# Expert phase: ordering of the first weight loads against the first row gather, and the Pool sequence around the indirect row DMAs

A Trainium2 kernel in raw Bass, reviewed for correctness before it was run.

## The reference

~~~python
import math
import jax
import jax.numpy as jnp
from jax import lax
import numpy as np
D_MODEL = 1024
BATCH = 1
SEQ = 1024
DEPTH = 1
DN_HEAD_DIM = 64
DN_WIDTH = D_MODEL // 4
DN_HEADS = DN_WIDTH // DN_HEAD_DIM
DN_CONV = 4
DN_CHUNK = 64
AT_HEAD_DIM = 64
AT_WIDTH = D_MODEL // 2
AT_HEADS = AT_WIDTH // AT_HEAD_DIM
WINDOWS = ((128, 1), (512, 4), (2048, 16))
AT_BLOCK = 128
N_BUCKETS = 32
MAX_DISTANCE = 2048
CV_WIDTH = D_MODEL // 4
CV_KERNEL = 31
MIX_WIDTH = DN_WIDTH + AT_WIDTH + CV_WIDTH
N_IN = 4 * DN_WIDTH + 2 * DN_HEADS + 3 * AT_WIDTH + 2 * CV_WIDTH
N_GROUPS = 4
EXPERTS_PER_GROUP = 8
N_EXPERTS = N_GROUPS * EXPERTS_PER_GROUP
TOP_K = 2
D_EXPERT = D_MODEL // 2
MOE_BLOCK = 128
NEG_INF = -1e30
EPS = 1e-6
kernel_name = 'hymba_style_deltanet_dilated_conformer_hmoe'
def _rms_norm(x, g):
    xf = x.astype(jnp.float32)
    return (xf * lax.rsqrt(jnp.mean(xf * xf, axis=-1, keepdims=True) + EPS) * g).astype(x.dtype)
def _layer_norm(x, g, b):
    xf = x.astype(jnp.float32)
    mu = jnp.mean(xf, axis=-1, keepdims=True)
    var = jnp.mean(jnp.square(xf - mu), axis=-1, keepdims=True)
    return ((xf - mu) * lax.rsqrt(var + EPS) * g + b).astype(x.dtype)
def _l2norm(x):
    return x * lax.rsqrt(jnp.sum(x * x, axis=-1, keepdims=True) + EPS)
def _causal_depthwise_conv(x, w):
    width, ch = w.shape
    return lax.conv_general_dilated(x, w[:, None, :], window_strides=(1,), padding=[(width - 1, 0)],
                                    dimension_numbers=('NWC', 'WIO', 'NWC'), feature_group_count=ch)
def _chunked_gated_delta_rule(q, k, v, g, beta):
    bsz, heads, seq, dk = q.shape
    dv = v.shape[-1]
    n = seq // DN_CHUNK
    q, k, v = (t.reshape(bsz, heads, n, DN_CHUNK, t.shape[-1]) for t in (q, k, v))
    g, beta = (t.reshape(bsz, heads, n, DN_CHUNK) for t in (g, beta))
    G = jnp.cumsum(g, axis=-1)
    idx = jnp.arange(DN_CHUNK)
    causal = idx[:, None] >= idx[None, :]
    strict = idx[:, None] > idx[None, :]
    decay = jnp.exp(jnp.where(causal, G[..., :, None] - G[..., None, :], -jnp.inf))
    kb = k * beta[..., None]
    a_mat = jnp.where(strict, jnp.einsum('bhnid,bhnjd->bhnij', kb, k) * decay, 0.0)
    eye = jnp.eye(DN_CHUNK, dtype=a_mat.dtype)
    t_mat = lax.linalg.triangular_solve(a_mat + eye, jnp.broadcast_to(eye, a_mat.shape),
                                        left_side=True, lower=True, unit_diagonal=True)
    e_g = jnp.exp(G)[..., None]
    w_mat = t_mat @ (kb * e_g)
    u_mat = t_mat @ (v * beta[..., None])
    qk = jnp.einsum('bhnid,bhnjd->bhnij', q, k) * decay
    q_dec = q * e_g
    k_dec = k * jnp.exp(G[..., -1:] - G)[..., None]
    g_last = jnp.exp(G[..., -1])[..., None, None]
    def step(state, xs):
        w_c, u_c, qk_c, qd_c, kd_c, gl_c = xs
        v_new = u_c - w_c @ state
        o_c = qd_c @ state + qk_c @ v_new
        state = state * gl_c + jnp.swapaxes(kd_c, -1, -2) @ v_new
        return state, o_c
    xs = tuple(jnp.moveaxis(t, 2, 0) for t in (w_mat, u_mat, qk, q_dec, k_dec, g_last))
    state0 = jnp.zeros((bsz, heads, dk, dv), q.dtype)
    _, o = lax.scan(step, state0, xs)
    return jnp.moveaxis(o, 0, 2).reshape(bsz, heads, seq, dv)
def _gated_deltanet(q, k, v, z, a, b, conv_w, a_log, dt_bias, out_norm):
    out_dtype = q.dtype
    bsz, seq, _ = q.shape
    qkv = jax.nn.silu(_causal_depthwise_conv(jnp.concatenate([q, k, v], axis=-1), conv_w))
    q, k, v = jnp.split(qkv, 3, axis=-1)
    def heads(t):
        return t.reshape(bsz, seq, DN_HEADS, DN_HEAD_DIM).transpose(0, 2, 1, 3).astype(jnp.float32)
    q, k, v = heads(q), heads(k), heads(v)
    q = _l2norm(q) * (DN_HEAD_DIM ** -0.5)
    k = _l2norm(k)
    beta = jnp.swapaxes(jax.nn.sigmoid(b.astype(jnp.float32)), 1, 2)
    g = -jnp.exp(a_log.astype(jnp.float32)) * jax.nn.softplus(a.astype(jnp.float32) + dt_bias.astype(jnp.float32))
    g = jnp.swapaxes(g, 1, 2)
    o = jnp.swapaxes(_chunked_gated_delta_rule(q, k, v, g, beta), 1, 2)
    zf = z.reshape(bsz, seq, DN_HEADS, DN_HEAD_DIM).astype(jnp.float32)
    o = _rms_norm(o, out_norm.astype(jnp.float32)) * jax.nn.silu(zf)
    return o.reshape(bsz, seq, DN_WIDTH).astype(out_dtype)
def _t5_bucket(dist):
    max_exact = N_BUCKETS // 2
    d = jnp.maximum(dist, 1).astype(jnp.float32)
    log_bucket = max_exact + (jnp.log(d / max_exact) / math.log(MAX_DISTANCE / max_exact)
                              * (N_BUCKETS - max_exact)).astype(jnp.int32)
    return jnp.where(dist < max_exact, dist, jnp.minimum(log_bucket, N_BUCKETS - 1))
def _dilated_band_attention(q, k, v, rel_bias, window, dilation):
    bsz, seq, heads, hd = q.shape
    n_back = window // dilation
    length = seq // dilation
    padded = -(-length // AT_BLOCK) * AT_BLOCK
    nb = padded // AT_BLOCK
    bs = bsz * dilation
    def strided(t):
        t = t.reshape(bsz, length, dilation, heads, hd).transpose(0, 2, 1, 3, 4)
        return t.reshape(bs, length, heads, hd)
    qs = jnp.pad(strided(q), ((0, 0), (0, padded - length), (0, 0), (0, 0))).reshape(bs, nb, AT_BLOCK, heads, hd)
    def band(t):
        t = jnp.pad(strided(t), ((0, 0), (AT_BLOCK, padded - length), (0, 0), (0, 0)))
        t = t.reshape(bs, nb + 1, AT_BLOCK, heads, hd)
        return jnp.concatenate([t[:, :-1], t[:, 1:]], axis=2)
    kb, vb = band(k), band(v)
    rel = jnp.arange(AT_BLOCK)[:, None] + AT_BLOCK - jnp.arange(2 * AT_BLOCK)[None, :]
    key_idx = (jnp.arange(nb)[:, None] - 1) * AT_BLOCK + jnp.arange(2 * AT_BLOCK)[None, :]
    valid = ((rel >= 0) & (rel <= n_back))[None] & (key_idx >= 0)[:, None, :]
    bias = rel_bias[_t5_bucket(dilation * jnp.clip(rel, 0, n_back))]
    scores = jnp.einsum('bnqhd,bnkhd->bnhqk', qs, kb) + jnp.transpose(bias, (2, 0, 1))
    scores = jnp.where(valid[None, :, None], scores, NEG_INF)
    m = jnp.max(scores, axis=-1, keepdims=True)
    p = jnp.exp(scores - m)
    s = jnp.sum(p, axis=-1)
    o = jnp.einsum('bnhqk,bnkhd->bnqhd', p, vb) / jnp.swapaxes(s, 2, 3)[..., None]
    lse = jnp.swapaxes(m[..., 0] + jnp.log(s), 2, 3)
    def unstrided(t):
        t = t.reshape(bsz, dilation, padded, *t.shape[3:])[:, :, :length]
        t = jnp.swapaxes(t, 1, 2)
        return t.reshape(bsz, seq, *t.shape[3:])
    return unstrided(o), unstrided(lse)
def _dilated_attention(q, k, v, q_norm, k_norm, rel_bias):
    out_dtype = q.dtype
    bsz, seq, _ = q.shape
    def heads(t):
        return t.reshape(bsz, seq, AT_HEADS, AT_HEAD_DIM)
    q = _rms_norm(heads(q), q_norm).astype(jnp.float32) * (AT_HEAD_DIM ** -0.5)
    k = _rms_norm(heads(k), k_norm).astype(jnp.float32)
    v = heads(v).astype(jnp.float32)
    table = rel_bias.astype(jnp.float32)
    outs, lses = [], []
    for window, dilation in WINDOWS:
        o_g, lse_g = _dilated_band_attention(q, k, v, table, window, dilation)
        outs.append(o_g)
        lses.append(lse_g)
    weights = jax.nn.softmax(jnp.stack(lses), axis=0)
    o = jnp.einsum('gbsh,gbshd->bshd', weights, jnp.stack(outs))
    return o.reshape(bsz, seq, AT_WIDTH).astype(out_dtype)
def _conformer_conv(u, dw, dw_b, ln_g, ln_b):
    a, gate = jnp.split(u, 2, axis=-1)
    y = a * jax.nn.sigmoid(gate)
    y = _causal_depthwise_conv(y, dw) + dw_b
    y = _layer_norm(y, ln_g, ln_b)
    return jax.nn.silu(y)
def _hierarchical_moe(h, rg_w, rg_b, re_w, re_b, w_gate, w_up, w_down):
    bsz, seq, d = h.shape
    xt = h.reshape(-1, d)
    n_tok = xt.shape[0]
    g_logits = (xt @ rg_w).astype(jnp.float32) + rg_b.astype(jnp.float32)
    g_sel = jnp.argmax(g_logits, axis=-1)
    p_group = jnp.take_along_axis(jax.nn.softmax(g_logits, axis=-1), g_sel[:, None], axis=-1)
    e_logits = ((xt @ re_w).astype(jnp.float32) + re_b.astype(jnp.float32)).reshape(n_tok, N_GROUPS, EXPERTS_PER_GROUP)
    e_logits = jnp.take_along_axis(e_logits, g_sel[:, None, None], axis=1)[:, 0]
    top_v, top_i = lax.top_k(e_logits, TOP_K)
    gate = p_group * jax.nn.softmax(top_v, axis=-1)
    expert_id = g_sel[:, None] * EXPERTS_PER_GROUP + top_i
    n_assign = n_tok * TOP_K
    flat_e = expert_id.reshape(-1)
    order = jnp.argsort(flat_e)
    sorted_e = flat_e[order]
    tok = order // TOP_K
    counts = jnp.bincount(flat_e, length=N_EXPERTS)
    padded = (counts + MOE_BLOCK - 1) // MOE_BLOCK * MOE_BLOCK
    pad_end = jnp.cumsum(padded)
    pad_start = pad_end - padded
    start = jnp.cumsum(counts) - counts
    dest = pad_start[sorted_e] + jnp.arange(n_assign) - start[sorted_e]
    n_blocks = n_assign // MOE_BLOCK + N_EXPERTS
    buf = jnp.zeros((n_blocks * MOE_BLOCK, d), xt.dtype).at[dest].set(xt[tok])
    block_expert = jnp.minimum(jnp.searchsorted(pad_end, jnp.arange(n_blocks) * MOE_BLOCK, side='right'), N_EXPERTS - 1)
    def expert_block(args):
        xb, e = args
        hb = jax.nn.silu(xb @ w_gate[e]) * (xb @ w_up[e])
        return hb @ w_down[e]
    yb = lax.map(expert_block, (buf.reshape(n_blocks, MOE_BLOCK, d), block_expert))
    y_sorted = yb.reshape(-1, d)[dest] * gate.reshape(-1)[order][:, None].astype(xt.dtype)
    out = jnp.zeros((n_tok, d), xt.dtype).at[tok].add(y_sorted)
    return out.reshape(bsz, seq, d)
def setup_inputs(seed: int = 0) -> dict:
    key = jax.random.key(seed)
    ks = jax.random.split(key, 24)
    L = DEPTH
    def nrm(k, shape, scale):
        return jax.random.normal(k, shape, jnp.float32) * scale
    dt = jnp.exp(jax.random.uniform(ks[5], (L, DN_HEADS), minval=math.log(1e-3), maxval=math.log(1e-1)))
    return {
        'x': nrm(ks[0], (BATCH, SEQ, D_MODEL), 1.0),
        'norm_mix': 1.0 + nrm(ks[1], (L, D_MODEL), 0.02),
        'w_in': nrm(ks[2], (L, D_MODEL, N_IN), D_MODEL ** -0.5),
        'dn_conv': nrm(ks[3], (L, DN_CONV, 3 * DN_WIDTH), DN_CONV ** -0.5),
        'dn_a_log': jnp.log(jax.random.uniform(ks[4], (L, DN_HEADS), minval=1.0, maxval=16.0)),
        'dn_dt_bias': dt + jnp.log(-jnp.expm1(-dt)),
        'dn_out_norm': 1.0 + nrm(ks[6], (L, DN_HEAD_DIM), 0.02),
        'at_q_norm': 1.0 + nrm(ks[7], (L, AT_HEAD_DIM), 0.02),
        'at_k_norm': 1.0 + nrm(ks[8], (L, AT_HEAD_DIM), 0.02),
        'rel_bias': nrm(ks[9], (N_BUCKETS, AT_HEADS), 0.5),
        'cv_dw': nrm(ks[10], (L, CV_KERNEL, CV_WIDTH), CV_KERNEL ** -0.5),
        'cv_dw_bias': nrm(ks[11], (L, CV_WIDTH), 0.02),
        'cv_ln_g': 1.0 + nrm(ks[12], (L, CV_WIDTH), 0.02),
        'cv_ln_b': nrm(ks[13], (L, CV_WIDTH), 0.02),
        'w_out': nrm(ks[14], (L, MIX_WIDTH, D_MODEL), MIX_WIDTH ** -0.5),
        'norm_ffn': 1.0 + nrm(ks[15], (L, D_MODEL), 0.02),
        'router_group_w': nrm(ks[16], (L, D_MODEL, N_GROUPS), D_MODEL ** -0.5),
        'router_group_b': nrm(ks[17], (L, N_GROUPS), 0.01),
        'router_expert_w': nrm(ks[18], (L, D_MODEL, N_EXPERTS), D_MODEL ** -0.5),
        'router_expert_b': nrm(ks[19], (L, N_EXPERTS), 0.01),
        'ex_gate': nrm(ks[20], (L, N_EXPERTS, D_MODEL, D_EXPERT), D_MODEL ** -0.5),
        'ex_up': nrm(ks[21], (L, N_EXPERTS, D_MODEL, D_EXPERT), D_MODEL ** -0.5),
        'ex_down': nrm(ks[22], (L, N_EXPERTS, D_EXPERT, D_MODEL), D_EXPERT ** -0.5),
    }
def reference(x, norm_mix, w_in, dn_conv, dn_a_log, dn_dt_bias, dn_out_norm, at_q_norm, at_k_norm,
              rel_bias, cv_dw, cv_dw_bias, cv_ln_g, cv_ln_b, w_out, norm_ffn, router_group_w,
              router_group_b, router_expert_w, router_expert_b, ex_gate, ex_up, ex_down):
    splits = [DN_WIDTH] * 4 + [DN_HEADS] * 2 + [AT_WIDTH] * 3 + [2 * CV_WIDTH]
    offsets = [int(o) for o in np.cumsum(splits)[:-1]]
    for layer in range(DEPTH):
        h = _rms_norm(x, norm_mix[layer])
        proj = h @ w_in[layer]
        dq, dk, dv, dz, da, db, aq, ak, av, cu = jnp.split(proj, offsets, axis=-1)
        y_dn = _gated_deltanet(dq, dk, dv, dz, da, db, dn_conv[layer], dn_a_log[layer],
                               dn_dt_bias[layer], dn_out_norm[layer])
        y_at = _dilated_attention(aq, ak, av, at_q_norm[layer], at_k_norm[layer], rel_bias)
        y_cv = _conformer_conv(cu, cv_dw[layer], cv_dw_bias[layer], cv_ln_g[layer], cv_ln_b[layer])
        mixed = jnp.concatenate([y_dn, y_at, y_cv], axis=-1).astype(x.dtype)
        x = x + mixed @ w_out[layer]
        h = _rms_norm(x, norm_ffn[layer])
        x = x + _hierarchical_moe(h, router_group_w[layer], router_group_b[layer], router_expert_w[layer],
                                  router_expert_b[layer], ex_gate[layer], ex_up[layer], ex_down[layer])
    return x
_drawn_inputs = setup_inputs
def setup_inputs(seed=0):
    import zlib
    import numpy as np
    out = dict(_drawn_inputs(seed))
    spreads = {}
    factors = {'dn_out_norm': 12.251,
     'at_q_norm': 8.0,
     'at_k_norm': 6.009,
     'cv_ln_g': 11.572,
     'cv_ln_b': 4.465,
     'router_group_b': 17.519,
     'router_expert_b': 12.344,
     'norm_ffn': 3.178}
    for name, (base, spread) in spreads.items():
        noise = np.random.default_rng([zlib.crc32(name.encode()), seed]).standard_normal(out[name].shape)
        drawn = base * np.exp(spread * noise) if base else spread * noise
        out[name] = jnp.asarray(drawn.astype(out[name].dtype))
    for name, factor in factors.items():
        out[name] = (out[name] * factor).astype(out[name].dtype)
    return out
~~~

## The kernel before

This version passed the check below.

Parts that the change does not touch are left out, as marked.

~~~python
import math
from contextlib import ExitStack
import numpy as np
import concourse.bass as bass
from concourse import mybir
F32 = mybir.dt.float32
U32 = mybir.dt.uint32
ALU = mybir.AluOpType
ACT = mybir.ActivationFunctionType
AX = mybir.AxisListType
P = 128
SEQ = 1024
D = 1024
TILES = SEQ // P
KC = D // P
EPS = 1e-6
NEG = -1e30
DN_HEADS, HD = 4, 64
DN_W = DN_HEADS * HD
DN_TAPS = 4
AT_HEADS = 8
AT_W = AT_HEADS * HD
CV_W = 256
CV_TAPS = 31
N_IN = 4 * DN_W + 2 * DN_HEADS + 3 * AT_W + 2 * CV_W
WINDOWS = ((128, 1), (512, 4), (2048, 16))
N_BUCKETS, MAX_DISTANCE = 32, 2048
GROUPS, PER_GROUP = 4, 8
EXPERTS = GROUPS * PER_GROUP
DE = D // 2
FC = DE // P
NREL = SEQ + P
LEVELS = 7
C_ID, C_TRI, C_ONE, C_NEG, C_LVL = 0, P, 2 * P, 3 * P, 4 * P
C_BD = C_LVL + LEVELS * P
C_IOTA = C_BD + P
C_E = C_IOTA + P
C_J = C_E + EXPERTS
C_TOK = C_J + 8
C_HALF = C_TOK + TILES
C_J128 = C_HALF + 8
C_THR = C_J128 + 8
C_EJ = C_THR + 8
NCONST = C_EJ + 256
HALF = P // 2
PASSES = ([("whole", 0, 0), ("whole", 1, 1), ("second", 0, 1), ("halves", 16, 17),
# ... lines 47 to 50 left out
NP = len(PASSES)
EXTRA = 18
SLOTS = NP + EXTRA
RANKED = EXPERTS + 4
# ... lines 55 to 57 left out
COLUMN = [pass_column(n) for n in range(NP)]
def weight_loads():
# ... lines 60 to 65 left out
    for n, s in enumerate(order):
        freed = last[n - 3] if n >= 3 else None
        for m, part in enumerate(("gate", "up", "down")):
            after = n - 10 if freed is None else freed + (0.3, 0.6, 2.0)[m]
            issues.append((after, n, m, part, s, freed))
    return order, sorted(issues)
LOAD_ORDER, WEIGHT_ISSUES = weight_loads()
LOADED_AS = {s: n for n, s in enumerate(LOAD_ORDER)}
M_KEY, M_SAME, M_EYE, M_PLACE = 0, EXPERTS, 2 * EXPERTS, 3 * EXPERTS
NMOE = M_PLACE + RANKED
P_CVW = 0
P_DNW = P_CVW + 2 * CV_TAPS
P_GMIX = P_DNW + 6 * DN_TAPS
P_CVB = P_GMIX + KC
P_LNG = P_CVB + 2
P_LNB = P_LNG + 2
P_QN = P_LNB + 2
P_KN = P_QN + 1
P_ALOG = P_KN + 1
P_DT = P_ALOG + DN_HEADS
P_ON = P_DT + DN_HEADS
P_RB = P_ON + HD
P_RBIAS = P_RB + 36
NPARAM = P_RBIAS + GROUPS + EXPERTS
def shape_constants():
# ... lines 91 to 103 left out
    cols.append(np.broadcast_to(np.tile(np.arange(EXPERTS), 8), (P, 256)))
    return np.ascontiguousarray(np.concatenate([np.asarray(c, np.float32) for c in cols], 1))
def order_constants():
    part, e = np.arange(P)[:, None], np.arange(EXPERTS)[None, :]
    mine = part % EXPERTS
    column = np.arange(RANKED)[None, :]
    second = column >= EXPERTS
    sorted_as = column - EXPERTS * second
    takes = (sorted_as % 2 == mine // (EXPERTS // 2)) & (second == (part // EXPERTS % 2 == 1))
    cols = [np.broadcast_to(EXPERTS - 1.0 - e, (P, EXPERTS)), (e // (EXPERTS // 2) == mine // (EXPERTS // 2)),
            (e == mine), np.where(takes, sorted_as // 2, -1)]
# ... lines 115 to 137 left out
STEPS = projection_steps()
FIRST_QK = 28
FIRST_V = FIRST_QK + 2 * TILES
O_CU = N_IN - 2 * CV_W
WGROUPS = [(O_CU, 512), (0, 512), (512, 520), (1032, 512), (1544, 512), (2056, 512)]
GW = 520
DN_PIECES = (["split", "ss", "qkn", "norm", "gram", "inv1"]
             + [f"{s}{lv}" for lv in range(1, LEVELS) for s in ("x", "y")]
             + ["carry", "fresh", "emit", "osum", "onorm", "out"])
DN_LAG = len(DN_PIECES) // 2
# ... lines 148 to 186 left out
def build(nc, a, out, debug_stop=None):
    ctx = ExitStack()
    with ctx:
        def sem(name):
            return ctx.enter_context(nc.semaphore(name))
        arena = ctx.enter_context(nc.sbuf_tensor("arena", [P, 53200], F32))
        ps = ctx.enter_context(nc.psum_tensor("ps", [P, 8, 512], F32))
# ... lines 194 to 201 left out
        A, B, C, DV, E, F, G, H, I, J = 0, 8192, 16512, 24704, 28800, 34964, 41108, 43220, 45328, 47376
# ... lines 203 to 216 left out
        K = J + NCONST + NPARAM
# ... lines 218 to 237 left out
        AM = cut(E + 3072, 2, 4, P)
        T = cut(E + 4096, 4, P)
# ... lines 240 to 246 left out
        R = cut(K + 1792, DN_W)
# ... lines 248 to 321 left out
        WSIZE = KC * DE
# ... lines 323 to 331 left out
        gates_dram = nc.dram_tensor("gate_by_choice", [2 * SEQ, 1], F32).ap()
        h2_dram = nc.dram_tensor("h2_rows", [SEQ, D], F32).ap()
# ... lines 334 to 349 left out
        Z = small[:, 16:32].rearrange("p (u h) -> p u h", u=2)
# ... lines 351 to 365 left out
        bias_dram = nc.dram_tensor("bias_by_distance", [AT_HEADS, NREL], F32).ap()
# ... lines 367 to 448 left out
        experts_known = sem("experts_known")
        weights_in = {part: [sem(f"{part}_in{n}") for n in range(3)] for part in ("gate", "up", "down")}
        extra_in = [sem(f"extra_in{n}") for n in range(2)]
        extra_down_in = [sem(f"extra_down_in{n}") for n in range(2)]
        rows_in = [sem(f"rows_in{n}") for n in range(2)]
        idx_copied = sem("idx_copied")
        rows_turned = sem("rows_turned")
# ... lines 456 to 459 left out
        silu_done = sem("silu_done")
        act_done = sem("act_done")
        act_turned = sem("act_turned")
        actT_done = sem("actT_done")
        down_mm = sem("down_mm")
        y_v = sem("y_v")
        y_out = [sem(f"y_out{n}") for n in range(2)]
        y_all_out = sem("y_all_out")
        gates_done = sem("gates_done")
        gates_out = sem("gates_out")
        row_gate_in = sem("row_gate_in")
        def at_least(eng, s, value):
            if not isinstance(value, int) or value > 0:
                eng.wait_ge(s, value)
        def buffer_of(s):
            return LOADED_AS[s] % 3
        def weights_landed(s):
            return 16 * (LOADED_AS[s] // 3 + 1)
        def extras_loop(eng, body):
            more = eng.value_load(n_ov[0:1, 0:1], min_val=0, max_val=EXTRA)
            with eng.Fori(0, EXTRA // 2) as pair:
                for u in range(2):
                    with eng.If(more > 2 * pair + u):
                        body(2 * pair + u + NP, u, pair)
        def act_taken(step):
            glu = [n for n, s in enumerate(STEPS[:step + 1]) if s[1] == "glu"]
            return (dve_took, len(glu)) if STEPS[step][1] == "glu" else (act_took, step + 1 - len(glu))
        group_end = {g: max(n for n, s in enumerate(STEPS) if s[0] == g) + 1 for g in range(6)}
        pe_marks = {p: [p] for p in DN_PIECES if p not in ("ss", "qkn", "osum", "onorm")}
        pe_marks["split"] = ["split", "gb"]
        for lv in range(1, LEVELS - 1):
            pe_marks[f"y{lv}"] = [f"T{lv}", f"y{lv}"]
        act_marks = {"split": ["split", "decay"], "norm": ["norm"], "fresh": ["fresh"], "out": ["out"],
                     **{f"x{lv}": [f"x{lv}"] for lv in range(1, LEVELS)}}
        dve_marks = {**{p: [p] for p in ("ss", "qkn", "inv1", "carry", "emit", "osum", "onorm")}, "gram": ["gram", "am0", "qkD"],
                     **{f"y{lv}": ([f"T{lv}"] if lv < LEVELS - 1 else []) + [f"y{lv}"] for lv in range(1, LEVELS)}}
        pool_marks = {"split": ["tg", "sq"], "ss": ["rs"], "qkn": ["kb", "kdvb"], "gram": ["am1"],
                      **{f"x{lv}": [f"am{lv + 1}"] for lv in range(1, LEVELS - 1)}, "emit": ["osq"], "osum": ["ors"]}
        SCHEDULE = mixer_schedule()
        def in_order(marks):
            return [(ev[1], m) for ev in SCHEDULE if ev[0] == "dn" for m in marks.get(DN_PIECES[ev[2]], [])]
        PE_ORDER, ACT_ORDER, DVE_ORDER, POOL_ORDER = (in_order(m) for m in (pe_marks, act_marks, dve_marks, pool_marks))
        def pe_at(i, mark):
            return PE_ORDER.index((i, mark)) + 1
        def act_at(i, mark):
            return ACT_ORDER.index((i, mark)) + 1
        def dve_at(i, mark):
            return DVE_ORDER.index((i, mark)) + 1
        def pool_at(i, mark):
            return POOL_ORDER.index((i, mark)) + 1
        TURNS = []
        for ev in SCHEDULE:
            if ev[0] == "turn":
                TURNS += [("p", ev[1], g, c) for g, c in turn_groups(ev[1])]
            elif ev[0] == "att_out":
                TURNS.append(("o", ev[1], 0, 4))
        TAKER = ["v" if (n % 2) else "a" for n in range(len(TURNS))]
        def taken(idx):
            who = TAKER[idx]
            return (s_turned_a if who == "a" else s_turned_v), TAKER[:idx + 1].count(who)
        first_turn = {}
        last_turn = {}
        for n, (kind, m, g, c) in enumerate(TURNS):
            first_turn.setdefault((kind, m), n)
            last_turn[(kind, m)] = n
        def att_place(group):
            return mixT_at[:, group // 2, group % 2 * 512:(group % 2 + 1) * 512].rearrange("p (c n) -> p c n", c=4)
        block = ctx.enter_context(nc.Block())
        @block.sync
        def _(sp):
            sp.dma_start(cst, a["constants"]).then_inc(consts_in, 16)
            for t in range(TILES):
                sp.dma_start(x_all[:, t, :], a["x"][t * P:(t + 1) * P, :]).then_inc(x_in[t], 16)
            for g, (c0, width) in enumerate(WGROUPS):
                if g >= 2:
                    sp.wait_ge(proj_done, group_end[g - 2])
                sp.dma_start(wb[:, g % 2, :, 0:width],
                             a["w_in"][:, c0:c0 + width].rearrange("(k p) n -> p k n", p=P)).then_inc(w_in_sem[g % 2], 16)
                if g == 0:
                    sp.dma_start(tabE[0:N_BUCKETS + 1, :], a["distances"]).then_inc(onehot_in, 16)
            sp.wait_ge(proj_done, len(STEPS))
            sp.wait_ge(bias_out, 16)
            sp.dma_start(moe_c, a["order"]).then_inc(order_in, 16)
            for pair in range(AT_HEADS // 2):
                if pair >= 2:
                    sp.wait_ge(s_max, 2 * TILES * (pair - 1))
                src = bass.AP(tensor=bias_dram.tensor, offset=2 * pair * NREL, ap=[[1, P], [NREL, 2], [1, SEQ]])
                sp.dma_start(slab[:, pair % 2], src).then_inc(slab_in[pair % 2], 16)
            n_att = TILES * AT_HEADS
            sp.wait_ge(s_max, 3 * 2 * TILES)
            for k in range(KC):
                sp.dma_start(w_out[k], a["w_out"][k * P:(k + 1) * P, :]).then_inc(w_out_in, 16)
            sp.wait_ge(s_values, n_att)
            sp.wait_ge(s_turned_a, TAKER.count("a"))
            sp.wait_ge(s_turned_v, TAKER.count("v"))
            sp.dma_start(g_ffn, a["norm_ffn"]).then_inc(ffn_in, 16)
            sp.dma_start(router, a["router"].rearrange("(k p) n -> p k n", p=P)).then_inc(ffn_in, 16)
            for t in range(2):
                sp.dma_start(xs[:, t, :], a["x"][t * P:(t + 1) * P, :]).then_inc(xs_in[t], 16)
            sp.wait_ge(d_dve, len(DVE_ORDER))
            sp.wait_ge(d_pe, len(PE_ORDER))
            for t in range(TILES):
                sp.wait_ge(x2_done, t + 1)
                sp.dma_start(out[t * P:(t + 1) * P, :], xs[:, t % 2, :]).then_inc(x2_out[t % 2], 16)
                sp.wait_ge(h2_done, t + 1)
                sp.dma_start(h2_dram[t * P:(t + 1) * P, :], h2s[:, t % 2, :]).then_inc(h2_out[t % 2], 16)
                if t + 2 < TILES:
                    sp.wait_ge(x2_out[t % 2], 16 * (t // 2 + 1))
                    sp.wait_ge(x2_sq, t + 1)
                    sp.dma_start(xs[:, t % 2, :], a["x"][(t + 2) * P:(t + 3) * P, :]).then_inc(xs_in[t % 2], 16)
            places = {"gate": w_gate, "up": w_up, "down": w_down}
            used = {"gate": gate_mm, "up": up_mm, "down": down_mm}
            def load_weights(part, buf, expert, landed):
                return sp.dma_start(places[part][buf], a[f"ex_{part}"][bass.ds(expert, 1), :, :]
                                    .rearrange("e (k p) n -> p (e k) n", p=P)).then_inc(landed, 16)
            sp.wait_ge(out_mm, TILES)
            sp.wait_ge(experts_known, 1)
            for _, n, _, part, s, freed in WEIGHT_ISSUES:
                if freed is not None:
                    sp.wait_ge(used[part], freed + 1)
                if (n, part) == (2, "up"):
                    for u in range(2):
                        sp.wait_ge(x2_out[u], 16 * TILES // 2)
                    sp.wait_ge(x2_sq, TILES)
                    sp.wait_ge(route_v, 1)
                if (n, part) == (2, "down"):
                    sp.wait_ge(gates_done, 1)
                expert = sp.value_load(expert_of[0:1, s:s + 1], min_val=0, max_val=EXPERTS - 1)
                load_weights(part, n % 3, expert, weights_in[part][n % 3])
            sp.wait_ge(extras_ready, 1)
            def extra_weights(slot, u, pair):
                expert = sp.value_load(ov_e[0:1, bass.ds(2 * pair + u, 1)], min_val=0, max_val=EXPERTS - 1)
                sp.wait_ge(up_mm, slot - 1)
                load_weights("gate", u, expert, extra_in[u])
                load_weights("up", u, expert, extra_in[u])
                sp.wait_ge(down_mm, slot - 1)
                load_weights("down", u, expert, extra_down_in[u])
            extras_loop(sp, extra_weights)
            sp.wait_ge(y_all_out, 1)
        @block.tensor
        def _(pe):
            mm, tr = nc.tensor.matmul, nc.tensor.transpose
            pe.wait_ge(consts_in, 16)
            for t in range(TILES):
                pe.wait_ge(h_scaled, t + 1)
                if t >= 2:
                    pe.wait_ge(hT_done, 2 * (t - 1))
                for half in range(2):
                    for c in range(4):
                        k = 4 * half + c
                        last = tr(ps[:, 2 * (t % 2) + half, c * P:(c + 1) * P], x_all[:, t, k * P:(k + 1) * P], ident)
                    last.then_inc(hT_turned, 1)
            pe.wait_ge(params_in, 16)
            pe.wait_ge(onehot_in, 16)
            for c in range(3):
                last = mm(ps[0:AT_HEADS, 5 + c, 0:384], par[0:N_BUCKETS + 1, P_RB:P_RB + AT_HEADS],
                          tabE[0:N_BUCKETS + 1, c * 384:(c + 1) * 384], start=True, stop=True)
            last.then_inc(table_mm, 1)
            pe.wait_ge(hT_done, 2 * TILES)
            def turn_qk(j):
                pe.wait_ge(qk_normed, j + 1)
                if j >= 2:
                    pe.wait_ge(qk_out, j - 1)
                for c in range(4):
                    last = tr(ps[:, 4 + j % 2, c * P:(c + 1) * P], stage[:, j % 2, c * P:(c + 1) * P], ident)
                last.then_inc(qk_turned, 1)
            def project(n):
                g, kind, c, m = STEPS[n]
                if g != STEPS[max(n - 1, 0)][0] or n == 0:
                    pe.wait_ge(w_in_sem[g % 2], 16 * (g // 2 + 1))
                if n < FIRST_V:
                    bank = n % 4
                    if n >= 4:
                        pe.wait_ge(*act_taken(n - 4))
                else:
                    bank = (6, 7, 3)[m % 3]
                    if m >= 2:
                        pe.wait_ge(*act_taken(n - 3))
                w = wb[:, g % 2]
                for k in range(KC):
                    f = dict(start=(k == 0), stop=(k == KC - 1))
                    if kind in ("gate", "glu", "dn"):
                        col = {"gate": 2 + c, "glu": c, "dn": c % 4}[kind] * P
                        last = mm(ps[:, bank, :], w[:, k, col:col + P], hT[:, k, m * 512:(m + 1) * 512], **f)
                    elif kind == "z":
                        last = mm(ps[:, bank, 0:264], hT[:, k, m * P:(m + 1) * P], w[:, k, 256:520], **f)
                    else:
                        last = mm(ps[:, bank, :], hT[:, k, m * P:(m + 1) * P], w[:, k, 0:512], **f)
                last.then_inc(proj_done, 1)
            for n in range(FIRST_V):
                project(n)
                if n == 19:
                    pe.wait_ge(tap_done, 2 * CV_TAPS)
                    for half in range(2):
                        for c2 in range(2):
                            last = mm(ps[:, 6 + half, :], ones, yc[:, c2, half * 512:(half + 1) * 512],
                                      start=(c2 == 0), stop=(c2 == 1))
                    last.then_inc(cv_mean, 1)
                if n == 22:
                    pe.wait_ge(cv_squared, 2)
                    for half in range(2):
                        for c2 in range(2):
                            last = mm(ps[:, 6 + half, :], ones, ypad[:, c2, half * 512:(half + 1) * 512],
                                      start=(c2 == 0), stop=(c2 == 1))
                    last.then_inc(cv_var, 1)
                if n > FIRST_QK and n - FIRST_QK - 1 < 16:
                    turn_qk(n - FIRST_QK - 1)
                if n == FIRST_QK + 7:
                    pe.wait_ge(gate_v, 4)
                    pe.wait_ge(cv_varsb, 1)
                    mm(ps[:, 6, 0:32], tri, g_col, start=True, stop=True)
                    mm(ps[:, 6, 32:64], ones, g_col, start=True, stop=True).then_inc(cv_mean, 1)
            D0, D1, D2, PV, TB = 0, 1, 2, 3, 4
            def dn(i, k):
                if k >= len(DN_PIECES):
                    return
                piece = DN_PIECES[k]
                if piece == "split":
                    if i == 0:
                        pe.wait_ge(dn_silu, 6)
                        pe.wait_ge(*act_taken(FIRST_V - 2))
                        pe.wait_ge(gate_a, 5)
                    else:
                        pe.wait_ge(d_dve, dve_at(i - 1, "y3"))
                    for c in range(6):
                        last = tr(ps[:, c // 4, (c % 4) * P:(c % 4 + 1) * P], dconv[:, c, i * P:(i + 1) * P], ident)
                    last.then_inc(d_pe, 1)
                    pe.wait_ge(d_pool, pool_at(i, "tg"))
                    if i:
                        pe.wait_ge(d_act, act_at(i - 1, "x4"))
                    mm(ps[:, D2, :], ones, Tg.rearrange("p h n -> p (h n)"), start=True, stop=False)
                    for h in range(4):
                        last = mm(ps[:, D2, h * P:(h + 1) * P], ident, negm, start=False, stop=(h == 3))
                    last.then_inc(d_pe, 1)
                elif piece == "norm":
                    pe.wait_ge(d_dve, dve_at(i, "qkn"))
                    pe.wait_ge(d_pool, pool_at(i, "kb"))
                    if i:
                        pe.wait_ge(d_dve, dve_at(i - 1, "y5"))
                    for pair in range(2):
                        cols = slice(pair * P, (pair + 1) * P)
# ... lines 701 to 906 left out
            def turn_rows(slot, u, landed):
                pe.wait_ge(rows_in[u], landed)
                at_least(pe, rowsT_a, slot)
                at_least(pe, rowsT_v, slot)
# ... lines 911 to 919 left out
            def times_weights(to, rowsT, n_k, weights, left, right, cols):
# ... lines 921 to 927 left out
                return last
            def landed_for(part, n):
                for s in dict.fromkeys(PASSES[n][1:]):
                    pe.wait_ge(weights_in[part][buffer_of(s)], weights_landed(s))
                return buffer_of(PASSES[n][1]), buffer_of(PASSES[n][2])
            def gate_up(n):
# ... lines 934 to 938 left out
                at_least(pe, act_done, n)
                landed_for("up", n)
                times_weights(3, hgT[:, n % 2], KC, w_up, left, right, slice(0, DE)).then_inc(up_mm, 1)
            def down(n):
# ... lines 943 to 975 left out
        def _(v):
# ... lines 977 to 1149 left out
            for ev in SCHEDULE:
                if ev[0] == "scores":
                    n = ev[1]
                    pair, i, hh = attention_step(n)
                    L = (i + 1) * P
# ... lines 1155 to 1404 left out
        def _(act):
# ... lines 1406 to 1515 left out
            for ev in SCHEDULE:
# ... lines 1517 to 1520 left out
                elif ev[0] == "scores":
                    n = ev[1]
                    L = (attention_step(n)[1] + 1) * P
# ... lines 1524 to 1560 left out
                    rows2(t - 1)
            rows2(TILES - 1)
            act.wait_ge(route_v, 1)
            f(gexp, gexp, ACT.Exp)
            f(e_diff, e_diff, ACT.Exp).then_inc(route_a, 1)
            act.wait_ge(list_mm, 2 * TILES)
            f(code, ps[:, 7, 0:256], ACT.Copy).then_inc(codeT_done, 1)
            act.wait_ge(list_mm, 2 * TILES + 1)
            f(codeT[0:2 * EXPERTS, 0, :], ps[0:2 * EXPERTS, 5, 128:256], ACT.Copy).then_inc(codeT_done, 1)
            f(codeT[0:2 * EXPERTS, 1, :].rearrange("p (r n) -> p r n", r=2),
              ps[0:2 * EXPERTS, 5, 128:128 + HALF].unsqueeze(1).to_broadcast([2 * EXPERTS, 2, HALF]), ACT.Copy).then_inc(codeT_done, 1)
            def rowsT(slot, u):
                act.wait_ge(rows_turned, slot + 1)
                at_least(act, up_mm, slot - 1)
                f(hgT[:, u, 0:4, :], ps[:, 0, :].rearrange("p (k n) -> p k n", k=4), ACT.Copy).then_inc(rowsT_a, 1)
            def gate(slot):
                act.wait_ge(gate_mm, slot + 1)
                at_least(act, act_done, slot)
                f(silu_g, ps[:, 2, :], ACT.Silu).then_inc(silu_done, 1)
            def put_act(slot):
                act.wait_ge(act_turned, slot + 1)
                at_least(act, down_mm, slot)
                f(actT.rearrange("p k n -> p (k n)"), ps[:, 4, :], ACT.Copy).then_inc(actT_done, 1)
            act.wait_ge(gates_done, 1)
            with nc.allow_non_contiguous_dma(reason="one gate of a choice per element"):
                act.dma_start(gates_dram.rearrange("(c t p) o -> p (c t o)", c=2, t=TILES), gates.rearrange("p c t -> p (c t)"))\
                   .then_inc(gates_out, 16)
            rowsT(0, 0)
            for n in range(NP):
                gate(n)
                if n + 1 < NP:
                    rowsT(n + 1, (n + 1) % 2)
                put_act(n)
            def extra(slot, u, pair):
                rowsT(slot, u)
                gate(slot)
                put_act(slot)
            act.wait_ge(extras_ready, 1)
            extras_loop(act, extra)
        @block.gpsimd
        def _(pool):
            tt, ts = nc.gpsimd.tensor_tensor, nc.gpsimd.tensor_scalar
            pool.wait_ge(consts_in, 16)
            for t in range(TILES):
                pool.wait_ge(sumsq_done, t + 1)
                ts(ss[:, t:t + 1], ss[:, t:t + 1], 1.0 / D, EPS, ALU.mult, ALU.add).then_inc(meansq_done, 1)
                pool.wait_ge(meansq_done, t + 1)
                tt(rs[:, t:t + 1], ss[:, t:t + 1], half_neg[:, 0:1], ALU.pow).then_inc(rms_done, 1)
            for j in range(16):
                pool.wait_ge(*act_taken(FIRST_QK + j))
                if j:
                    pool.wait_ge(qk_ss, j)
                tt(sqb, stage[:, j % 2, :], stage[:, j % 2, :], ALU.mult).then_inc(qk_sq, 1)
                pool.wait_ge(qk_ss, j + 1)
                if j >= 2:
                    pool.wait_ge(qk_normed, j - 1)
                tt(rs2[:, j % 2, :], ss2[:, j % 2, :], half_neg, ALU.pow).then_inc(qk_rs, 1)
            pool.wait_ge(qk_turned, 16)
            pool.wait_ge(gate_a, 5)
            def dn(i, k):
                if k >= len(DN_PIECES):
                    return
                piece = DN_PIECES[k]
                ti = slice(4 * i, 4 * i + 4)
                h4 = lambda x: x.rearrange("p (h d) -> p h d", d=HD)
                if piece == "split":
                    if i:
                        pool.wait_ge(d_pe, pe_at(i - 1, "gb"))
                    for h in range(4):
                        last = ts(Tg[:, h, :], tri, g_col[:, 4 * i + h:4 * i + h + 1], None, ALU.mult)
                    last.then_inc(d_pool, 1)
                    pool.wait_ge(d_act, act_at(i, "split"))
                    if i:
                        pool.wait_ge(d_dve, dve_at(i - 1, "ss"))
                    if i >= 2:
                        pool.wait_ge(d_dve, dve_at(i - 2, "osum"))
                    tt(dsq, tok[:, 0:512], tok[:, 0:512], ALU.mult).then_inc(d_pool, 1)
                elif piece == "ss":
                    pool.wait_ge(d_dve, dve_at(i, "ss"))
                    tt(drs, dss, half_neg, ALU.pow).then_inc(d_pool, 1)
                elif piece == "qkn":
                    pool.wait_ge(d_dve, dve_at(i, "qkn"))
                    if i:
                        pool.wait_ge(d_pe, pe_at(i - 1, "norm"))
                    if i >= 2:
                        pool.wait_ge(d_pe, pe_at(i - 2, "emit"))
                    tt(h4(kb), h4(tok[:, 256:512]), bc_h(beta[:, ti]), ALU.mult).then_inc(d_pool, 1)
                    tt(h4(kd[i % 2]), h4(tok[:, 256:512]), bc_h(ekd[:, ti]), ALU.mult)
                    tt(h4(vb[i % 2]), h4(tok[:, 512:768]), bc_h(beta[:, ti]), ALU.mult)
                    nc.gpsimd.drain().then_inc(d_pool, 1)
                elif piece == "gram":
                    pool.wait_ge(d_dve, dve_at(i, "gram"))
                    if i:
                        pool.wait_ge(d_pe, pe_at(i - 1, f"x{LEVELS - 1}"))
                    tt(AM[:, 1], At, bc_f(lvl(1), 4), ALU.mult).then_inc(d_pool, 1)
                elif piece[0] == "x" and int(piece[1:]) < LEVELS - 1:
                    lv = int(piece[1:]) + 1
                    if lv == 2:
                        pool.wait_ge(d_dve, dve_at(i, "inv1"))
                    else:
                        pool.wait_ge(d_pe, pe_at(i, f"x{lv - 2}"))
                    tt(AM[:, lv % 2], At, bc_f(lvl(lv), 4), ALU.mult).then_inc(d_pool, 1)
                elif piece == "emit":
                    pool.wait_ge(d_dve, dve_at(i, "emit"))
                    tt(dsq[:, 0:256], o1, o1, ALU.mult).then_inc(d_pool, 1)
                elif piece == "osum":
                    pool.wait_ge(d_dve, dve_at(i, "osum"))
                    tt(drs[:, 0:4], dss[:, 0:4], half_neg[:, 0:4], ALU.pow).then_inc(d_pool, 1)
            for ev in SCHEDULE:
                if ev[0] == "dn":
                    dn(ev[1], ev[2])
            pool.wait_ge(d_dve, len(DVE_ORDER))
            for t in range(TILES):
                pool.wait_ge(x2_sq, t + 1)
                ts(ss[:, t:t + 1], ss[:, t:t + 1], 1.0 / D, EPS, ALU.mult, ALU.add).then_inc(x2_ms, 1)
                pool.wait_ge(x2_ms, t + 1)
                tt(rs[:, t:t + 1], ss[:, t:t + 1], half_neg[:, 0:1], ALU.pow).then_inc(x2_rs, 1)
            def gather(slot, u, rows):
                at_least(pool, rows_turned, slot - 1)
                tt(tok_t[:, u:u + 1], zero256[:, 0:1], zero256[:, 0:1], ALU.add)
                nc.gpsimd.drain()
                nc.gpsimd.indirect_dma_start(hg[:, u, :], None, h2_dram, bass.IndirectOffsetOnAxis(ap=rows, axis=0),
                                             bounds_check=SEQ - 1, oob_is_err=False).then_inc(rows_in[u], 16)
            def fetch_gates(to, places):
                nc.gpsimd.indirect_dma_start(to, None, gates_dram, bass.IndirectOffsetOnAxis(ap=places, axis=0),
                                             bounds_check=2 * SEQ - 1, oob_is_err=False).then_inc(row_gate_in, 16)
            def add_rows(slot, u, before, rows):
                pool.wait_ge(y_v, slot + 1)
                at_least(pool, y_out[1 - u], before)
                tt(dst_t[:, u:u + 1], zero256[:, 0:1], zero256[:, 0:1], ALU.add)
                nc.gpsimd.drain()
                nc.gpsimd.indirect_dma_start(out, bass.IndirectOffsetOnAxis(ap=rows, axis=0), ys[:, u, :], None,
                                             bounds_check=SEQ - 1, oob_is_err=False, compute_op=ALU.add).then_inc(y_out[u], 16)
            def rows_of(n):
                return tok_of[:, COLUMN[n]:COLUMN[n] + 1]
            def add_pass(n):
                add_rows(n, n % 2, 16 * ((n + 1) // 2), rows_of(n))
            pool.wait_ge(hg_zero, 1)
            pool.wait_ge(slots_ready, 1)
            for u in range(2):
                pool.wait_ge(h2_out[u], 16 * TILES // 2)
                pool.wait_ge(x2_out[u], 16 * TILES // 2)
            gather(0, 0, rows_of(0))
            gather(1, 1, rows_of(1))
            pool.wait_ge(gates_out, 16)
            for n in range(NP):
                if n + 2 < NP:
                    gather(n + 2, n % 2, rows_of(n + 2))
                if n:
                    add_pass(n - 1)
                    pool.wait_ge(row_gate_in, 16 * n)
                fetch_gates(row_gate[:, n:n + 1], dst_of[:, COLUMN[n]:COLUMN[n] + 1])
            add_pass(NP - 1)
            pool.wait_ge(y_out[(NP - 1) % 2], 16 * ((NP - 1) // 2 + 1))
            def extra(slot, u, pair):
                nc.gpsimd.tensor_copy(tok_b[:, u:u + 1], tok_of[:, bass.ds(slot, 1)])
                nc.gpsimd.tensor_copy(gate_b[:, u:u + 1], dst_of[:, bass.ds(slot, 1)])
                nc.gpsimd.drain()
                gather(slot, u, tok_b[:, u:u + 1])
                fetch_gates(row_gate[:, NP + u:NP + u + 1], gate_b[:, u:u + 1])
                add_rows(slot, u, 16 * (pair + NP // 2 + u), tok_b[:, u:u + 1])
                pool.wait_ge(y_out[u], 16 * (pair + NP // 2 + 1))
            pool.wait_ge(extras_ready, 1)
            extras_loop(pool, extra)
            nc.gpsimd.drain().then_inc(y_all_out, 1)
def lay_out(inputs):
    f = {k: np.asarray(v) for k, v in inputs.items()}
    cols = [f["cv_dw"][0].T.reshape(2, P, CV_TAPS).transpose(1, 0, 2).reshape(P, -1),
            f["dn_conv"][0].T.reshape(6, P, DN_TAPS).transpose(1, 0, 2).reshape(P, -1),
            f["norm_mix"][0].reshape(KC, P).T,
            f["cv_dw_bias"][0].reshape(2, P).T, f["cv_ln_g"][0].reshape(2, P).T, f["cv_ln_b"][0].reshape(2, P).T,
            np.tile(f["at_q_norm"][0], 2)[:, None], np.tile(f["at_k_norm"][0], 2)[:, None],
            np.broadcast_to(f["dn_a_log"][0], (P, DN_HEADS)), np.broadcast_to(f["dn_dt_bias"][0], (P, DN_HEADS)),
            np.broadcast_to(f["dn_out_norm"][0], (P, HD))]
    table = np.ones((P, 36), np.float32)
    table[:N_BUCKETS, :AT_HEADS] = f["rel_bias"]
    cols.append(table)
    cols.append(np.broadcast_to(np.concatenate([f["router_group_b"][0], f["router_expert_b"][0]]), (P, GROUPS + EXPERTS)))
    return {
        "x": f["x"].reshape(SEQ, D), "constants": shape_constants(), "distances": distance_constants(),
        "params": np.ascontiguousarray(np.concatenate(cols, 1)), "order": order_constants(),
        "w_in": f["w_in"].reshape(D, N_IN), "w_out": f["w_out"].reshape(D, D),
        "norm_ffn": np.ascontiguousarray(np.broadcast_to(f["norm_ffn"][0], (P, D))),
        "router": np.ascontiguousarray(np.concatenate([f["router_group_w"][0], f["router_expert_w"][0]], 1)),
        "ex_gate": f["ex_gate"][0], "ex_up": f["ex_up"][0], "ex_down": f["ex_down"][0],
    }
def kernel(**inputs):
    import concourse.bacc as _bacc
    from concourse.bass_utils import run_bass_kernel_spmd as _run
    arrays = lay_out(inputs)
    nc = _bacc.Bacc("TRN2", target_bir_lowering=False, num_devices=1)
    args = {k: nc.dram_tensor(f"in_{k}", v.shape, mybir.dt.from_np(v.dtype), kind="ExternalInput").ap()
            for k, v in arrays.items()}
    out = nc.dram_tensor("out", [SEQ, D], F32, kind="ExternalOutput").ap()
    build(nc, args, out)
    r = _run(nc, [{f"in_{k}": v for k, v in arrays.items()}], core_ids=[0])
    return r.results[0]["out"].reshape(1, SEQ, D)
~~~

## The change

The first gather of token rows should not share the DMA engines with the bulk of the weight prefetch, so the sync queue loads the first gate matrix and then holds the first up matrix, and every load behind it, until that gather has landed. The Pool queue also loses the drain that stood before each row gather and each accumulating row store. Those DMAs take their indices straight from `tok_of` or `tok_b`, so the queue should reach them sooner.

~~~diff
--- before.py
+++ after.py
@@ -576,8 +576,10 @@
             sp.wait_ge(experts_known, 1)
             for _, n, _, part, s, freed in WEIGHT_ISSUES:
                 if freed is not None:
                     sp.wait_ge(used[part], freed + 1)
+                if (n, part) == (0, "up"):
+                    sp.wait_ge(rows_in[0], 16)
                 if (n, part) == (2, "up"):
                     for u in range(2):
                         sp.wait_ge(x2_out[u], 16 * TILES // 2)
                     sp.wait_ge(x2_sq, TILES)
@@ -1677,9 +1679,8 @@
                 tt(rs[:, t:t + 1], ss[:, t:t + 1], half_neg[:, 0:1], ALU.pow).then_inc(x2_rs, 1)
             def gather(slot, u, rows):
                 at_least(pool, rows_turned, slot - 1)
                 tt(tok_t[:, u:u + 1], zero256[:, 0:1], zero256[:, 0:1], ALU.add)
-                nc.gpsimd.drain()
                 nc.gpsimd.indirect_dma_start(hg[:, u, :], None, h2_dram, bass.IndirectOffsetOnAxis(ap=rows, axis=0),
                                              bounds_check=SEQ - 1, oob_is_err=False).then_inc(rows_in[u], 16)
             def fetch_gates(to, places):
                 nc.gpsimd.indirect_dma_start(to, None, gates_dram, bass.IndirectOffsetOnAxis(ap=places, axis=0),
@@ -1687,9 +1688,8 @@
             def add_rows(slot, u, before, rows):
                 pool.wait_ge(y_v, slot + 1)
                 at_least(pool, y_out[1 - u], before)
                 tt(dst_t[:, u:u + 1], zero256[:, 0:1], zero256[:, 0:1], ALU.add)
-                nc.gpsimd.drain()
                 nc.gpsimd.indirect_dma_start(out, bass.IndirectOffsetOnAxis(ap=rows, axis=0), ys[:, u, :], None,
                                              bounds_check=SEQ - 1, oob_is_err=False, compute_op=ALU.add).then_inc(y_out[u], 16)
             def rows_of(n):
                 return tok_of[:, COLUMN[n]:COLUMN[n] + 1]
~~~

## The check

The check is the build for the chip, then a run in the instruction-level simulator with its race detector on. The run must end, and the outputs must be finite and agree with the reference within bounds. The ways it can end:

A. it passes
B. a data race: two accesses to the same memory (SBUF, PSUM or DRAM) that nothing orders, a PSUM bank conflict among them
C. a semaphore race: a wait that different increments can meet, or an increment or clear that is not ordered with a wait and can change what the wait sees
D. deadlock or hang: instructions wait on each other for ever, whether the build finds the cycle, the simulator stops, or the run times out
E. NaN or inf turns up in an output or on the way
F. wrong values: finite, but they differ from the reference by more than the check allows
G. a read of memory that was never written or still holds another tile's data, or an access out of bounds
H. the build refuses the kernel: no space, an operand or instruction that the hardware rules do not allow, or a check of the builder such as low-precision accumulation
I. the chip stops the program with an error

## The review, before the run

**New wait on the sync queue: deadlock.** `WEIGHT_ISSUES` gives the first three loads the keys -10, -9 and -8. The order is therefore gate 0, up 0, down 0, gate 1 and so on. Sync now stops at up 0 on `sp.wait_ge(rows_in[0], 16)`.

`gather(0, 0, rows_of(0))` supplies those 16. It waits for `hg_zero`, `slots_ready`, and both `h2_out` and `x2_out` at 16 * 8 / 2 = 64. Sync issues all eight stores of each kind, four per semaphore, in the tile loop before any weight load. The routing tables (`moe_c`, `router`) are also loaded earlier. For slot 0, `at_least(pool, rows_turned, -1)` emits no wait.

Reaching `slots_ready` takes routing, the list matmuls and the `codeT` copies. In the visible code these wait on routing and list semaphores, not on expert weights. Pass 0 cannot precede the gather, because its rows come from it. No cycle is found; the PE and Vector list code is not fully shown.

**Semaphore `rows_in[0]`.** It rises to 16 from slot 0 and to 32 from slot 2. Slot 2's gather waits for `rows_turned` >= 1, and PE raises that only after its own wait on `rows_in`. The two sets of 16 increments cannot mix, so only the first gather can bring the count to 16. Sync may see a larger count, which is harmless with a greater-or-equal wait. Sync already waits this way on `gate_mm` while PE keeps incrementing it.

**Weight buffers.** The wait only delays loads. `freed`, `route_v`, `x2_out`, `x2_sq` and `gates_done` still guard the same loads, and the landing counts are unchanged.

**Removed drains: index reads.** In the passes, `rows` is a column of `tok_of`. Pool does not write it, and it is covered by `pool.wait_ge(slots_ready, 1)`. In `extra`, Pool does write `tok_b` and `gate_b`, but the drain after the two `tensor_copy` calls remains and stands before `gather`, `fetch_gates` and `add_rows`. No DMA in the Pool code reads `tok_t` or `dst_t`, so the removed drains published no index.

**Removed drains: data operands.**
- `hg[:, u]` is overwritten only after `rows_turned` >= slot - 1, which means slot - 2 has been turned.
- `ys[:, u]` is read after `y_v` >= slot + 1.
- Consecutive accumulating stores into `out` are separated by the wait on `y_out[1 - u]`. For slot 1 this is 16 on `y_out[0]`; for slot 2 it is 16 on `y_out[1]`.
- `fetch_gates` for pass 0 still follows `pool.wait_ge(gates_out, 16)` on the same queue.

All these waits stand on Pool ahead of the DMA and do not depend on a drain.

**Reuse of `tok_b` and `gate_b`.** `extra` ends with a wait on `y_out[u]`. `y_v` before that implies that the rows and row gate of this slot were consumed. The next copy into the same column is ordered.

**Least trusted place.** `tt(tok_t[:, u:u + 1], zero256..., ALU.add)` and its `dst_t` twin rewrite the same column every second slot. No reader and now no drain separates the rewrites in the passes. A strict detector could report write after write on one engine.

Against that, both writes are on one in-order engine and store the same zeros. Each Q7 core serves the same 16 partitions in both instructions, so no cross-core dependency arises; the Trainium skill's GPSIMD Engine Reference warns only about reads of another core's partitions. The `Tg` loop also relies on in-order Pool completion, signalling only on the last of four writes. `zero256` is only read here.

**End of kernel.** The last `nc.gpsimd.drain().then_inc(y_all_out, 1)` remains, as do the `y_out` waits before it.

**Numerics, shapes and build.** No operand, shape, dtype or arithmetic changes. `rows_in` is defined before the block.

Chances: A 82%, B 9%, C 3%, D 3%, E 0.5%, F 1%, G 0.5%, H 0.5%, I 0.5%.

Forecast: A

## The result

The version failed with a data race.

~~~text
RaceCondition: Single-core race (core 0)
WRITE(arena) without proper synchronization with prior op WRITE(arena) which is Pool instruction #206, but this WRITE is only synchronized with Pool instructions through #205.
Prior Instruction I-10835 :  PL TensorTensor wait:S[x2_out1]>=64 out=[dt.float32@arena_set+7144:[[53200, 128], [1, 1]]] in=[dt.float32@arena_set+6144:[[53200, 128], [1, 1]], dt.float32@arena_set+6144:[[53200, 128], [1, 1]]] op=AluOpType.add 
Current Instruction I-10845 :  PL TensorTensor wait:S[rows_turned]>=1 out=[dt.float32@arena_set+7144:[[53200, 128], [1, 1]]] in=[dt.float32@arena_set+6144:[[53200, 128], [1, 1]], dt.float32@arena_set+6144:[[53200, 128], [1, 1]]] op=AluOpType.add 
~~~

## The repair

A later version passed the same check. Against the failing version:

~~~diff
--- before.py
+++ after.py
@@ -1671,30 +1671,35 @@
             for ev in SCHEDULE:
                 if ev[0] == "dn":
                     dn(ev[1], ev[2])
             pool.wait_ge(d_dve, len(DVE_ORDER))
             for t in range(TILES):
                 pool.wait_ge(x2_sq, t + 1)
                 ts(ss[:, t:t + 1], ss[:, t:t + 1], 1.0 / D, EPS, ALU.mult, ALU.add).then_inc(x2_ms, 1)
                 pool.wait_ge(x2_ms, t + 1)
                 tt(rs[:, t:t + 1], ss[:, t:t + 1], half_neg[:, 0:1], ALU.pow).then_inc(x2_rs, 1)
+            def behind_register_wait(scratch):
+                tt(scratch, zero256[:, 0:1], zero256[:, 0:1], ALU.add)
+                nc.gpsimd.drain()
             def gather(slot, u, rows):
                 at_least(pool, rows_turned, slot - 1)
-                tt(tok_t[:, u:u + 1], zero256[:, 0:1], zero256[:, 0:1], ALU.add)
+                if not isinstance(slot, int):
+                    behind_register_wait(tok_t[:, u:u + 1])
                 nc.gpsimd.indirect_dma_start(hg[:, u, :], None, h2_dram, bass.IndirectOffsetOnAxis(ap=rows, axis=0),
                                              bounds_check=SEQ - 1, oob_is_err=False).then_inc(rows_in[u], 16)
             def fetch_gates(to, places):
                 nc.gpsimd.indirect_dma_start(to, None, gates_dram, bass.IndirectOffsetOnAxis(ap=places, axis=0),
                                              bounds_check=2 * SEQ - 1, oob_is_err=False).then_inc(row_gate_in, 16)
             def add_rows(slot, u, before, rows):
                 pool.wait_ge(y_v, slot + 1)
                 at_least(pool, y_out[1 - u], before)
-                tt(dst_t[:, u:u + 1], zero256[:, 0:1], zero256[:, 0:1], ALU.add)
+                if not isinstance(slot, int):
+                    behind_register_wait(dst_t[:, u:u + 1])
                 nc.gpsimd.indirect_dma_start(out, bass.IndirectOffsetOnAxis(ap=rows, axis=0), ys[:, u, :], None,
                                              bounds_check=SEQ - 1, oob_is_err=False, compute_op=ALU.add).then_inc(y_out[u], 16)
             def rows_of(n):
                 return tok_of[:, COLUMN[n]:COLUMN[n] + 1]
             def add_pass(n):
                 add_rows(n, n % 2, 16 * ((n + 1) // 2), rows_of(n))
             pool.wait_ge(hg_zero, 1)
             pool.wait_ge(slots_ready, 1)
             for u in range(2):
~~~

## Which parts matter

Each of these was run through the same check:

- only the part of the repair at lines 1680 to 1682 (from `def gather(slot, u, rows):`) of the failing version: failed with a data race, as before

## Why

The failure comes from the two deleted `nc.gpsimd.drain()` lines. The scratch writes in front of them were left in place: `tt(tok_t[:, u:u + 1], zero256[:, 0:1], zero256[:, 0:1], ALU.add)` in `gather`, and its twin on `dst_t` in `add_rows`. Each rewrites one column of two, chosen by `u`, so the same column is written again two slots later. In the passes, the deleted drains were the only lines that ordered the first write before the second.

The two instructions in the message can be placed.

- The prior one carries `wait:S[x2_out1]>=64`. That is the last wait before `gather(0, 0, rows_of(0))`, since 16 * 8 / 2 = 64 and `at_least` emits nothing for slot 0. It is the `tt` on `tok_t[:, 0:1]`.
- `gather(1, 1, ...)` follows and writes column 1. Its threshold is 0, so it has no wait either.
- The loop then starts with n = 0 and calls `gather(2, 0, ...)`, whose threshold is 2 - 1 = 1. That is the current instruction, with `wait:S[rows_turned]>=1`. It writes `tok_t[:, 0:1]` again, and both instructions in the message give `out` at `arena_set+7144`.

The wait on `rows_turned` does not order the two writes. It goes back through PE and `rows_in[0]` to the first indirect DMA. That DMA was queued after the first `tt`, but nothing now made it wait for that `tt` to finish. Neither the first `tt` nor any Pool compute instruction after it up to the second write has a `then_inc`, so no semaphore tells of its completion by then. Hence the message: the prior write is #206, and the later one is synchronized only through #205. Which instruction #205 is, the message does not say. The preceding Pool compute instruction in the code is the last `rs` write with `.then_inc(x2_rs, 1)`, which would fit.

The repair guards both calls with `if not isinstance(slot, int):`. In the passes, `slot` is a Python integer, so neither scratch write is emitted and there is nothing left to race. In `extra`, `slot` is a loop expression, and `behind_register_wait` emits the `tt` with its drain behind it, as in the version before. In the passes this cures the race by removing the accesses; it is not a way around the check.

Both guards are needed. With only the `gather` part, the run still failed with a data race. The code accounts for that: `add_rows(0, 0, ...)` at n = 1 and `add_rows(2, 0, ...)` at n = 3 both write `dst_t[:, 0:1]`, and no drain remains between them in the passes. The message of that run is not printed, so the exact pair is inferred. The `add_rows` part alone was not run; the printed message, which comes from `gather`, says it would still fail.

The new `sp.wait_ge(rows_in[0], 16)` has nothing to do with the fault. The repair leaves it in place and the version passes.

The evidence does not settle whether the dynamic loop needs its `tt` and drain. `extra` has its own drain after the two `tensor_copy` calls, and that would separate one trip's scratch write from the next.

## On a chip

Probably only the checker objects to the reported pair: both writes put the sum of the same `zero256` column into the same place, and no printed line reads `tok_t` or `dst_t`. The Trainium skill's "GPSIMD Engine Reference" says that consecutive Pool instructions are no barrier between the Q7 cores, but that each core serves its own 16 partitions of every instruction in turn, so two writes to one column do not cross cores. This rests on that page and the printed code; it was not run on a chip. It does not cover the other effect of the deleted drains: the message shows the wait on `rows_turned` on the `tt`, and whether the DMA behind it needs a drain to stay behind that wait is not settled here.

## The review in hindsight

The review named the very writes that failed as its least trusted place ("A strict detector could report write after write on one engine"), but gave B 9% and chose A. It went wrong at "Against that, both writes are on one in-order engine and store the same zeros". That argues harmlessness on the chip, while the check includes a race detector that asks whether the second write is ordered after the first.

Its supporting analogy does not carry over: "The `Tg` loop also relies on in-order Pool completion". Those four writes go to different slices, `Tg[:, h, :]`, so none overwrites another, and the last of them carries `.then_inc(d_pool, 1)`, while no Pool compute instruction from the first `tok_t` write to the second carries an increment. The next rewrite of `Tg` stands behind `pool.wait_ge(d_pe, pe_at(i - 1, "gb"))`.

The code gave the opposite hint. Pool waits on its own semaphore between dependent instructions, as in `pool.wait_ge(meansq_done, t + 1)`, and drains after the `tensor_copy` pair. Listing what orders `gather(0, 0, ...)` before `gather(2, 0, ...)` on `tok_t[:, 0:1]` would have left only the deleted drain.

The deadlock, `rows_in` and index-read arguments fit the passing repair, which keeps the new sync wait and has no drain in the passes.

## What to carry to other kernels

When a drain is removed, list every access in front of it whose completion no later wait confirms, and find the next conflicting access to the same bytes, scratch that nobody reads included. Program order on one engine did not satisfy this race detector, and neither did a semaphore chain through a DMA queued behind the write, because that DMA does not wait for the write. Where write and drain are both shown to serve no purpose, remove both together (the repair kept the pair where the wait value is a loop expression), and treat every copy of the pattern: repairing only `gather` here still failed.
